# A change to a kernel

A Trainium2 kernel in raw Bass. Each change is traced through the code before it is run; then its result is given, and at the end why.

## The inputs

From the reference program:

~~~python
D_MODEL = 1024
BATCH = 1
SEQ = 1024
DEPTH = 1
RET_HEADS = 4
RET_DK = 128
RET_DV = 256
RET_CHUNK = 128
NSA_HEADS = 8
NSA_KV_GROUPS = 2
NSA_GROUP_HEADS = NSA_HEADS // NSA_KV_GROUPS
NSA_DK = 64
CMP_BLOCK = 32
CMP_STRIDE = 16
CMP_HIDDEN = 256
SEL_BLOCK = 64
SEL_TOPK = 8
WINDOW = 512
D_FF = 2816
CONV_W = 3
EPS = 1e-6
NEG = -1e30
FORCE = 1e9
IN_SIZES = (RET_HEADS * RET_DK, RET_HEADS * RET_DK, RET_HEADS * RET_DV, RET_HEADS * RET_DV,
            NSA_HEADS * NSA_DK,
            NSA_KV_GROUPS * NSA_DK, NSA_KV_GROUPS * NSA_DK, NSA_KV_GROUPS * NSA_DK,
            NSA_KV_GROUPS * NSA_DK, NSA_KV_GROUPS * NSA_DK, NSA_KV_GROUPS * NSA_DK,
            3 * NSA_HEADS, D_MODEL, D_MODEL)
N_IN = sum(IN_SIZES)
_first_inputs = first_inputs
_narrow_inputs = first_inputs
D_MIX = D_MODEL
D_RWKV = D_MIX // 2
D_S5 = D_MIX - D_RWKV
RWKV_HEAD = 64
N_RWKV_HEADS = D_RWKV // RWKV_HEAD
LORA_W = 64
LORA_A = 64
LORA_G = 128
S5_CH = 16
S5_STATE = 64
def setup_inputs(seed=0):
    out = dict(first_inputs(seed))
    for name, value in second_inputs(seed + 1).items():
        if name != "x":
            out[name + "_2"] = value
    return out
def setup_inputs(seed=0):
    import zlib
    import numpy as np
    out = dict(_drawn_inputs(seed))
    spreads = {}
    factors = {'cmp_b1_v': 3.581,
     'b_ada_2': 8.0,
     'rw_w2_2': 8.0,
     'rw_a0_2': 8.0,
     'rw_a2_2': 4.957,
     'rw_k_k_2': 23.07,
     'rw_k_a_2': 7.902,
     'rw_lnx_w_2': 32.166,
     'rw_lnx_b_2': 200.0,
     's5_a_re_2': 64.0,
     's5_a_im_2': 64.0,
     's5_log_dt_2': 64.0,
     's5_b_re_2': 64.0,
     's5_b_im_2': 64.0,
     's5_c_re_2': 64.0,
     's5_c_im_2': 64.0,
     's5_b_glu_2': 28.746,
     's5_gain_2': 24.631}
    for name, (base, spread) in spreads.items():
        noise = np.random.default_rng([zlib.crc32(name.encode()), seed]).standard_normal(out[name].shape)
        drawn = base * np.exp(spread * noise) if base else spread * noise
        out[name] = __import__('jax').numpy.asarray(drawn.astype(out[name].dtype))
    for name, factor in factors.items():
        out[name] = (out[name] * factor).astype(out[name].dtype)
    return out
~~~

## The kernel

This version passes the check below. Parts that the changes do not touch are left out, as marked.

~~~python
from contextlib import ExitStack, contextmanager
import numpy as np
import concourse.bass as bass
from concourse import mybir
P = 128
F32 = mybir.dt.float32
F32R = mybir.dt.float32r
ACT = mybir.ActivationFunctionType
ALU = mybir.AluOpType
AX = mybir.AxisListType.X
S = 1024
D = 1024
KD = D // P
NT = S // P
HALF = 512
NH = S // HALF
FT = 2816 // P
EPS = 1e-6
RQ, RK, RV, RG, NQ = 0, 4, 8, 16, 24
KCR, VCR, KS, VS, KW, VW, GA, GB, GATE = 28, 29, 30, 31, 32, 33, 34, 42, 50
N_PROJ = 51
GATE_COL = 4352
N_GATE = 24
RET_H, RET_DK, RET_DV = 4, 128, 256
NSA_H, NSA_G, NSA_D = 8, 2, 64
NC_PAD, N_CMP = 64, 63
CMP_LEN, CMP_STRIDE, CMP_HID = 32, 16, 256
N_BLK, SEL_K = 16, 8
# ... lines 29 to 36 left out
STEP = 8
# ... lines 38 to 44 left out
    def at(self, name, kib, shape, dtype=F32):
        return self.nc.alloc_sbuf_tensor_at(name, shape, dtype, offset=ARENA + int(kib * KB))
@contextmanager
def phase(nc, names, banks=()):
    with ExitStack() as ctx:
        sems = {n: nc.alloc_semaphore(name=f"{n}_{nc.next_id()}") for n in names.split()}
# ... lines 51 to 53 left out
        nc.clear_and_free_semaphores(list(sems.values()))
        nc.all_engine_barrier()
class Steps:
    def __init__(self, eng, sem, base=0):
        self.eng, self.sem, self.base, self.n = eng, sem, base, 0
    def do(self, ins):
        self.n += 1
        ins.then_inc(self.sem, 1)
        return ins
    def wait(self):
        self.eng.wait_ge(self.sem, self.base + self.n)
    def link(self, ins):
        self.do(ins)
        self.wait()
def both(names):
    return " ".join(f"{n}{b}" for n in names.split() for b in range(2)) + " "
def repeat(eng, n, body, between=None):
    body(0)
    if between:
        between(eng)
    if n == 2:
        body(1)
    elif n > 2:
        with eng.Fori(1, n) as p:
            body(p)
def pairs(eng, n, body, between=None):
    def both_parities(p):
        for b in range(2):
            body(p, b)
# ... lines 83 to 89 stand in the diff
    names += "acc_read0 acc_read1 vector_step scalar_step stored0 stored1 loaded0 loaded1 epilogue_a0 epilogue_a1 epilogue_b0 epilogue_b1 " + extra
    names += RMS_SEMS if norm else ""
    banks = [(n, [P, NH, HALF], F32) for n in ("acc0", "acc1", "tot")[0:3 if norm else 2]]
    hi, lo = rhs
    last_unit = n_units + (1 if then is not None else 0)
    ready_units = 0 if first is None else 1
    def nth(u):
        return u // 2 + 1 - (ready_units if u % 2 == 0 else 0)
    assert then is None or n_units % 2 == 0
    with phase(nc, names, banks) as (block, s, ps):
        acc = [ps["acc0"], ps["acc1"]]
        if norm:
            norm.programs(block, s, ps["tot"], NORM_AT)
        @block.sync
        def _(sp):
            for u in range(ready_units, last_unit):
# ... lines 106 to 108 left out
                tiles, view = (KD, then) if u == n_units else (k_tiles, weight(u))
                sp.dma_start(raw[b][:, 0:tiles, :], view).then_inc(s[f"weight_loaded{b}"], 16)
        @block.gpsimd
        def _(pool):
            for u in range(ready_units, last_unit):
                b = u % 2
                tiles = KD if u == n_units else k_tiles
                pool.wait_ge(s[f"weight_loaded{b}"], 16 * nth(u))
                if u >= 2:
                    pool.wait_ge(s[f"products_done{b}"], u // 2)
                pool_high(nc, w_hi[b][:, 0:tiles, :], raw[b][:, 0:tiles, :], mem.one).then_inc(s[f"hi_done{b}"], 1)
                pool.wait_ge(s[f"hi_done{b}"], nth(u))
                nc.gpsimd.tensor_tensor(w_lo[b][:, 0:tiles, :], raw[b][:, 0:tiles, :], w_hi[b][:, 0:tiles, :],
# ... lines 122 to 127 stand in the diff
                b = u % 2
                if u >= ready_units:
                    pe.wait_ge(s[f"split_done{b}"], nth(u))
                if u >= 2:
                    pe.wait_ge(s[f"acc_read{b}"], u // 2)
                ready = (lambda k: norm.ready(pe, k)) if norm and u == 0 else None
                three_pass(nc, acc[b], w_hi[b], w_lo[b], hi, lo, k_tiles, ready=ready).then_inc(s[f"products_done{b}"], 1)
        epilogue(block, s, acc, ps)
def pool_high(nc, out, x, one):
    return nc.gpsimd.tensor_tensor(out, x, one.unsqueeze(2).broadcast_to(x.shape), ALU.mult)
def three_pass(nc, acc, w_hi, w_lo, hi, lo, k_tiles, w_cols=slice(0, P), ready=None):
    last = None
    for k in range(k_tiles):
        if ready:
            ready(k)
        last = tile_products(nc, acc, w_hi, w_lo, hi, lo, k, k_tiles, w_cols)
    return last
def tile_products(nc, acc, w_hi, w_lo, hi, lo, k, k_tiles, w_cols=slice(0, P), halves=NH):
    for i, (w, x) in enumerate(((w_hi, hi), (w_hi, lo), (w_lo, hi))):
        for t in range(halves):
            last = nc.tensor.matmul(acc[:, t, :], w[:, k, w_cols], x[:, k, t * HALF:(t + 1) * HALF],
                                    start=(k == 0 and i == 0), stop=(k == k_tiles - 1 and i == 2))
# ... lines 150 to 154 left out
PRM = {}
# ... lines 156 to 161 left out
ADA = 256
# ... lines 163 to 170 left out
class FirstTiles:
    def __init__(self, nc, mem, env, ins, gain):
        self.nc, self.env, self.ins = nc, env, ins
# ... lines 174 to 179 left out
        self.rows = [mem.at(f"prm_rows{r}", 193 + 0.5 * r, [P, P]) for r in range(PRM_ROWS)]
# ... lines 181 to 184 left out
    def load_identity(self, sp, s):
        sp.dma_start(self.env["ident"][:], self.ins["k_ident"]).then_inc(s["const_loaded"], 16)
# ... lines 187 to 191 left out
    def act_part(self, act, s, halves):
        nc, env, stats = self.nc, self.env, self.stats
        def square(i):
            act.wait_ge(s[f"x_in{i}"], 16)
            if i >= 2:
                act.wait_ge(s["inverted"], i - 1)
            nc.scalar.activation(self.square[i % 2][:], self.xin[i][:], ACT.Square, accum_out=stats[:, 0, i:i + 1]).then_inc(s["squared"], 1)
        def root(i):
            act.wait_ge(s["inverted"], i + 1)
# ... lines 201 to 205 left out
        def high(i):
# ... lines 207 to 218 left out
    def dve_part(self, dve, s, normed, rows_ps):
        nc, env, stats = self.nc, self.env, self.stats
        steps = Steps(dve, s["start_step"])
        def inverse(i):
            dve.wait_ge(s["squared"], i + 1)
            steps.link(nc.vector.tensor_scalar(stats[:, 1, i:i + 1], stats[:, 0, i:i + 1], 1.0 / D, EPS, ALU.mult, ALU.add))
            nc.vector.reciprocal(stats[:, 1, i:i + 1], stats[:, 1, i:i + 1]).then_inc(s["inverted"], 1)
        def diagonal(i):
# ... lines 227 to 231 left out
            nc.vector.tensor_scalar(self.diag[i % 2][:], env["ident"][:], stats[:, 2, i:i + 1], None, ALU.mult).then_inc(s["diag_done"], 1)
# ... lines 233 to 243 left out
        def low(i):
            c = slice(i * P, (i + 1) * P)
            dve.wait_ge(s["hi_done"], i + 1)
            nc.vector.tensor_tensor(env["lo"][:, :, c], self.mid[i % 2][:], env["hi"][:, :, c], ALU.subtract).then_inc(s["lo_done"], 1)
# ... lines 248 to 263 left out
    def turn_raw(self, pe, s, halves, i):
        nc, ident = self.nc, self.env["ident"]
# ... lines 266 to 284 left out
    def turn_rows(self, pe, s, rows_ps):
        nc, ident = self.nc, self.env["ident"]
# ... lines 287 to 292 left out
def rms_programs(nc, mem, env, block, s, tot, name, at, tails, act_middle=None, ready_sums=None):
    xT, ones, ident = env["xT"], env["ones"], env["ident"]
# ... lines 295 to 326 left out
        steps = Steps(dve, s["norm_step"])
# ... lines 328 to 347 left out
class SplitNorm:
    pool_unit = 1
    def __init__(self, nc, mem, env, name, gain=None, scale=None, shift=None, sums=None):
        self.nc, self.mem, self.env, self.name, self.gain, self.scale, self.shift = nc, mem, env, name, gain, scale, shift
        self.sums = sums
    def programs(self, block, s, tot, at, act_middle=None):
        nc, prm, xT, gain, scale, shift = self.nc, self.env["prm"], self.env["xT"], self.gain, self.scale, self.shift
        hi = self.env["hi"]
# ... lines 356 to 379 left out
    def first_low(self, dve):
        nc, hi, lo = self.nc, self.env["hi"], self.env["lo"]
# ... lines 382 to 384 left out
    def pool_part(self, pool):
        nc, hi, lo = self.nc, self.env["hi"], self.env["lo"]
# ... lines 387 to 394 left out
class TwoNorms(SplitNorm):
    def programs(self, block, s, tot, other, at):
        nc, prm, xT, hi = self.nc, self.env["prm"], self.env["xT"], self.env["hi"]
        ones, ident = self.env["ones"], self.env["ident"]
# ... lines 399 to 403 left out
        first, second = compact[:, 0:NT], compact[:, NT:2 * NT]
# ... lines 405 to 460 left out
def norm_out(nc, mem, env, name, gain, out, sums):
    xT, prm, ident, ones = env["xT"], env["prm"], env["ident"], env["ones"]
    diag = [mem.at(f"{name}_diag{k}", 104 + 0.5 * k, [P, P]) for k in range(KD)]
    compact = mem.at(f"{name}_compact", 110, [P, NT])
    rows = [mem.at(f"{name}_rows{i}", 128 + 4 * i, [P, D]) for i in range(NT)]
    o = out.rearrange("a (i p) d -> (a i) p d", p=P)
    TURNS = 3
    banks = [("tot", [P, HALF], F32)] + [(f"turn{b}", [P, KD, P], F32) for b in range(TURNS)]
# ... lines 469 to 513 left out
def residual_gemm(nc, mem, env, name, weight, rhs, k_tiles, first, sums, xsave, gate=None, norm=None):
    xT, prm = env["xT"], env["prm"]
    sq = mem.at(f"{name}_sq", 202.5, [P, S])
    def epilogue(block, s, acc, ps):
# ... lines 518 to 550 left out
    gemm(nc, mem, name, KD, k_tiles, weight, rhs, epilogue, extra="square_done sum_done x_kept " + (norm.SEMS if norm else ""), first=first,
         norm=norm)
# ... lines 553 to 560 left out
    first = list(range(FT))
# ... lines 562 to 583 left out
def feed_forward(nc, mem, env, name, up, down, kind, norm, sums, spill, xsave, gate=None, w_ada=None):
    xT, prm, ident, ones = env["xT"], env["prm"], env["ident"], env["ones"]
# ... lines 586 to 1060 left out
            steps = Steps(dve, s["vector_step"])
# ... lines 1062 to 1271 left out
def projections_and_retention(nc, mem, env, w_in, projT, Y, s5d, N_, selT, ocmp, then, ins):
    prm, ident, hi, lo = env["prm"], env["ident"], env["hi"], env["lo"]
    N = len(PROJ_UNITS)
# ... lines 1275 to 1279 left out
    at = 104
# ... lines 1281 to 1288 left out
    on = [mem.at(f"ret_on{q}", 183 + q, [P, RET_DV]) for q in range(2)]
# ... lines 1290 to 1299 left out
    rows = mem.at("s5_rows", 172, [GP, 3, P])
# ... lines 1301 to 1330 left out
    bias = mem.at("cmp_bias", 190, [P, NSA_H, NC_PAD])
# ... lines 1332 to 1334 left out
    before = mem.at("cmp_before", 196, [P, N_BLK, N_BLK])
# ... lines 1336 to 1339 left out
    small = mem.at("cmp_small", 206.3125, [P, 4, NSA_H])
# ... lines 1341 to 1353 left out
    banks = [("acc0", [P, NH, HALF], F32), ("acc1", [P, NH, HALF], F32), ("tot", [P, NH, HALF], F32), ("turn", [P, HALF], F32), ("s5", [P, HALF], F32)]
    with phase(nc, names, banks) as (block, s, ps):
# ... lines 1356 to 1373 left out
        sc = side[:].rearrange("p (h c) -> p h c", c=NC_PAD)
# ... lines 1375 to 1506 left out
            def split(u):
                b = u % 2
                pool.wait_ge(s[f"weight_loaded{b}"], 16 * (u // 2 + 1))
                if u >= 2:
                    pool.wait_ge(s[f"products_done{b}"], u // 2)
                pool_high(nc, w_hi[b][:], raw[b][:], mem.one).then_inc(s[f"weight_high{b}"], 1)
                pool.wait_ge(s[f"weight_high{b}"], u // 2 + 1)
                nc.gpsimd.tensor_tensor(w_lo[b][:], raw[b][:], w_hi[b][:], ALU.subtract).then_inc(s[f"weight_split{b}"], 1)
# ... lines 1515 to 1870 left out
        def _(dve):
            steps = Steps(dve, s["vector_step"])
# ... lines 1873 to 1992 left out
            def s5_input_factors():
                wide = lambda v: v.unsqueeze(2).broadcast_to([P, GP, S5_C])
                t0, t1 = (x[:, :, 0:S5_C] for x in ct)
# ... lines 1996 to 2002 left out
            def s5_inputs(q):
# ... lines 2004 to 2011 left out
                t0, t1 = (x[:, :, 0:STEP, :] for x in tmp)
# ... lines 2013 to 2062 left out
            def s5_turns(known):
# ... lines 2064 to 2066 left out
                t0, t1 = (x[:, :, 0:n] for x in ct)
# ... lines 2068 to 2096 left out
            def copy_gates():
                nc.vector.memset(pg[:], 0.0).then_inc(s["pg_cleared"], 1)
                dve.wait_ge(s["gates_turned"], 1)
                nc.vector.tensor_copy(N_["gates"][:], gate_ps).then_inc(s["gates_copied"], 1)
            wide = [P, NSA_H, NC_PAD]
            def tile_softmax(i):
                dve.wait_ge(s["scores_done"], i + 1)
                dve.wait_ge(s["bias_in"], 16 * (i + 1))
                tt(e[:], sc, bias[:], ALU.add).then_inc(s["scores_taken"], 1)
                dve.wait_ge(s["scores_taken"], i + 1)
                steps.link(nc.vector.tensor_reduce(small[:, 0, :], e[:], AX, ALU.max))
                tt(e[:], e[:], small[:, 0, :].unsqueeze(2).broadcast_to(wide), ALU.subtract).then_inc(s["exp_in"], 1)
                dve.wait_ge(s["exp_done"], i + 1)
# ... lines 2110 to 2140 left out
            def tile_output(i):
                dve.wait_ge(s["o_done"], i + 1)
                if i > 0:
                    dve.wait_ge(s["o_stored"], 16 * i)
                gates = N_["gates"][:, i, 0:NSA_H].unsqueeze(2).broadcast_to([P, NSA_H, NSA_D])
                tt(o_tile[:].rearrange("p (h d) -> p h d", d=NSA_D), side[:].rearrange("p (h d) -> p h d", d=NSA_D),
                   gates, ALU.mult).then_inc(s["o_taken"], 1)
            def copy_values(n):
# ... lines 2149 to 2152 left out
                dst = (N_["vs"], N_["vw"])[j]
                nc.vector.tensor_copy(dst[:, 4 * half:4 * half + 4, :].rearrange("p i c -> p (i c)"), side[:]).then_inc(s["vrow_copied"], 1)
# ... lines 2155 to 2217 left out
class SplitTiles:
    pool_unit = 1
    def __init__(self, nc, x, hi, lo):
        self.nc, self.x, self.hi, self.lo = nc, x, hi, lo
    def programs(self, block, s, tot, at):
        nc, x, hi, lo = self.nc, self.x, self.hi, self.lo
# ... lines 2224 to 2229 left out
        def _(dve):
            for k in range(KD):
                dve.wait_ge(s["hi_done"], k + 1)
                nc.vector.tensor_tensor(lo[:, k, :], x(k), hi[:, k, :], ALU.subtract).then_inc(s["lo_done"], 1)
# ... lines 2234 to 2237 left out
def load_queries(nc, sp, qh, projT, selT, ins, h, sem):
    sp.dma_start(qh[0:NSA_D], projT[h * NSA_D + NQ * P:(h + 1) * NSA_D + NQ * P, :]).then_inc(sem, 16)
    sp.dma_start(qh[NSA_D:NSA_D + N_BLK], selT[h // 4 * N_BLK:(h // 4 + 1) * N_BLK, :]).then_inc(sem, 16)
    sp.dma_start(qh[NSA_D + N_BLK:NSA_D + N_KROWS], ins["k_alibi"][h]).then_inc(sem, 16)
def split_queries(nc, steps, one, qh, q_high, q_low):
    low, blk = slice(0, NSA_D), slice(NSA_D, NSA_D + N_KROWS)
    for half in (low, slice(NSA_D, P)):
        steps.link(nc.gpsimd.tensor_tensor(q_high[half], qh[low], one[low].broadcast_to([NSA_D, S]), ALU.mult))
# ... lines 2246 to 2252 stand in the diff
        self.N, self.projT, self.selT, self.ins = N, projT, selT, ins
        self.one = mem.one
        self.raw = [mem.at(f"nsa_kraw{j}", 168 + 8 * j, [P, NSA_G, S]) for j in range(2)]
    def programs(self, block, s, tot, at):
        super().programs(block, s, tot, at)
        nc, N, raw, projT, ins = self.nc, self.N, self.raw, self.projT, self.ins
        rows = NSA_D + N_KROWS
        low = slice(0, NSA_D)
        @block.gpsimd
        def _(pool):
            for j, t in enumerate((KS, KW)):
# ... lines 2264 to 2270 stand in the diff
        @block.scalar
        def _(act):
            act.wait_ge(s["lo_done"], KD)
            for j, (both_parts, blk) in enumerate(((N["ks_both"], N["ks_blk"]), (N["kw_both"], N["kw_blk"]))):
                act.wait_ge(s["keys_in"], 64)
                nc.scalar.activation(both_parts[low], raw[j][low], ACT.Copy).then_inc(s["keys_high"], 1)
                nc.scalar.activation(blk[0:rows], raw[j][0:rows], ACT.Copy).then_inc(s["keys_rest"], 1)
        @block.vector
        def _(dve):
            for j, both_parts in enumerate((N["ks_both"], N["kw_both"])):
                dve.wait_ge(s["keys_high"], j + 1)
                nc.vector.tensor_tensor(both_parts[NSA_D:P], raw[j][low], both_parts[low], ALU.subtract).then_inc(s["keys_rest"], 1)
    def pool_part(self, pool):
        N, s = self.N, self.s
# ... lines 2285 to 2291 stand in the diff
        ks_blk=mem.at("nsa_ks_blk", 144, [P, NSA_G, S], F32R),
        kw_both=mem.at("nsa_kw_both", 152, [P, NSA_G, S], F32R),
        kw_blk=mem.at("nsa_kw_blk", 160, [P, NSA_G, S], F32R),
        vs=mem.at("nsa_vs", 36, [P, NT, P]),
        vw=mem.at("nsa_vw", 187, [P, NT, P]),
        gates=mem.at("nsa_gates", 205.5625, [P, NT, N_GATE]),
# ... lines 2298 to 2322 stand in the diff
    NG = len(GROUPS)
    before.append(NG)
    with phase(nc, names, banks) as (block, s, ps):
        def groups_of(j, parity=None):
            return [n for n in range(before[j], before[j + 1]) if parity is None or n % 2 == parity]
# ... lines 2328 to 2469 stand in the diff
            for j in range(NJ):
                if j + 1 < NJ:
# ... lines 2472 to 2482 stand in the diff
        mbuf = mem.at(f"{name}_other", 200, [P, S])
    st = [mem.at(f"{name}_stage{b}", (128 if store is not None else 92) + 4 * b, [P, S]) for b in range(2)]
    halves = lambda x: x.rearrange("p (h t) -> p h t", h=NH)
    def epilogue(block, s, acc, ps):
        @block.scalar
        def _(act):
            def body(p, b):
                u = 2 * p + b
                act.wait_ge(s[f"acc_read{b}"], p)
                act.dma_start(gbuf[b][:], gate[bass.ds(u * P, P), :]).then_inc(s[f"loaded{b}"], 16)
                act.wait_ge(s[f"loaded{b}"], 16 * p + 16)
                nc.scalar.activation(gbuf[b][:], gbuf[b][:], ACT.Sigmoid).then_inc(s[f"epilogue_a{b}"], 1)
                if store is not None:
                    act.wait_ge(s[f"acc_read{b}"], p + 1)
                    act.dma_start(store[bass.ds(u * P, P), :], st[b][:]).then_inc(s[f"stored{b}"], 16)
                else:
                    act.wait_ge(s["merged"], u)
                    act.dma_start(mbuf[:], other[bass.ds(u * P, P), :]).then_inc(s[f"stored{b}"], 16)
            pairs(act, KD, body)
            for b in range(2):
                act.wait_ge(s[f"stored{b}"], 16 * (KD // 2))
        @block.vector
        def _(dve):
            def body(p, b):
                u = 2 * p + b
                dve.wait_ge(s[f"products_done{b}"], p + 1)
                if store is not None:
                    dve.wait_ge(s[f"stored{b}"], 16 * p)
                dve.wait_ge(s[f"epilogue_a{b}"], p + 1)
                nc.vector.tensor_tensor(halves(st[b][:]), acc[b][:], halves(gbuf[b][:]), ALU.mult).then_inc(s[f"acc_read{b}"], 1)
                if store is None:
                    m_hi, m_lo = split
                    tile = lambda x: x[:, bass.ds(u, 1), :].rearrange("p k t -> p (k t)")
                    dve.wait_ge(s[f"acc_read{b}"], p + 1)
                    dve.wait_ge(s[f"stored{b}"], 16 * p + 16)
                    nc.vector.tensor_tensor(st[b][:], st[b][:], mbuf[:], ALU.add).then_inc(s["merged"], 1)
                    dve.wait_ge(s["merged"], u + 1)
                    nc.vector.tensor_scalar(tile(m_hi), st[b][:], 1.0, None, ALU.mult).then_inc(s[f"epilogue_b{b}"], 1)
                    dve.wait_ge(s[f"epilogue_b{b}"], p + 1)
                    nc.vector.tensor_tensor(tile(m_lo), st[b][:], tile(m_hi), ALU.subtract).then_inc(s["vector_step"], 1)
                    dve.wait_ge(s["vector_step"], u + 1)
            pairs(dve, KD, body)
    return epilogue
# ... lines 2526 to 2550 left out
    at, count = {}, {b: 0 for b in RWKV_BANKS}
# ... lines 2552 to 2624 left out
def rwkv(nc, mem, env, zT, rw, ins, then, channel):
    prm, ident, hi, lo, xT = env["prm"], env["ident"], env["hi"], env["lo"], env["xT"]
    T, NL = RWKV_TILES, RWKV_LEVELS
    at = rwkv_bank_uses()
    GT, H, ST, eyew = (mem.at(f"rw_{n}", 4 * i, [P, 16, L]) for i, n in enumerate(("GT", "H", "ST", "eyew")))
    rh = mem.at("rw_rh", 16, [P, S])
    Y = [mem.at(f"rw_y{b}", 20 + 4 * b, [P, S]) for b in range(2)]
# ... lines 2632 to 2653 left out
    rows = [slice(0, L), slice(L, P)]
# ... lines 2655 to 2660 left out
    banks = [(n, [P, 2, HALF], F32) for n in "XWPQ"]
    with phase(nc, names, banks) as (block, s, ps):
        X, W, PB, QB = (ps[n] for n in "XWPQ")
        def free(eng, b, *key):
            if at[(b, *key)] > 0:
                eng.wait_ge(s[f"read_{b}"], at[(b, *key)])
# ... lines 2667 to 2691 left out
        def _(pe):
# ... lines 2693 to 2890 left out
            def gates(f):
# ... lines 2892 to 3064 left out
                nc.scalar.activation(tile_of(hi, f), Y[f % 2][:], ACT.Copy).then_inc(s["high"], 1)
# ... lines 3066 to 3132 left out
            steps = Steps(pool, s["pool_step"])
# ... lines 3134 to 3186 left out
            nc.gpsimd.tensor_tensor(w_lo[:], raw[:], w_hi[:], ALU.subtract).then_inc(s["weight_split"], 1)
# ... lines 3188 to 3190 left out
            st = Steps(dve, s["vector_step"])
# ... lines 3192 to 3396 left out
def projections2_and_s5(nc, mem, env, w_in2, proj2T, uperm, yperm, xsave, gated, gate_rs, s5d, sums, rw, ins):
    prm, hi, lo, xT = env["prm"], env["hi"], env["lo"], env["xT"]
    units = list(range(UU, N_PROJ2)) + [ZLO, ZG] + list(range(ZLO))
    opened = {ZLO: rw["lora"], ZG: rw["glo"]}
    N, NU, NG = N_PROJ2 + 4, N_PROJ2 - UU, 4
# ... lines 3402 to 3433 left out
    norm = TwoNorms(nc, mem, env, "norm_mix2", gain=PRM["norm_final"], scale=ADA + 8, shift=ADA, sums=sums)
# ... lines 3435 to 3442 left out
    banks = [("acc0", [P, NH, HALF], F32), ("acc1", [P, NH, HALF], F32), ("tot", [P, NH, HALF], F32), ("zy", [P, NH, HALF], F32)]
    with phase(nc, names, banks) as (block, s, ps):
# ... lines 3445 to 3487 left out
        def _(pool):
            def split(u):
                b = u % 2
                pool.wait_ge(s[f"weight_loaded{b}"], 16 * (u // 2 + 1))
                if u >= 2:
                    pool.wait_ge(s[f"products_done{b}"], u // 2)
                n = tiles_of(u)
                pool_high(nc, w_hi[b][:, 0:n, :], raw[b][:, 0:n, :], mem.one).then_inc(s[f"weight_high{b}"], 1)
                pool.wait_ge(s[f"weight_high{b}"], u // 2 + 1)
                nc.gpsimd.tensor_tensor(w_lo[b][:, 0:n, :], raw[b][:, 0:n, :], w_hi[b][:, 0:n, :], ALU.subtract).then_inc(s[f"weight_split{b}"], 1)
# ... lines 3498 to 3545 left out
                nc.tensor.transpose(tot[0:NT, 1, 0:P], compact[:], env["ident"][:]).then_inc(s["gate_turned"], 1)
# ... lines 3547 to 3549 left out
                    last = nc.tensor.matmul(tot[:, h, c:c + P], env["ident"][0:NT, i:i + 1].broadcast_to([NT, P]), row[:], start=True, stop=True)
# ... lines 3551 to 3580 left out
        def _(act):
            rows = yperm.rearrange("(g o c) j m -> o j c g m", o=2, c=S5_C)
            def store(u):
# ... lines 3584 to 3587 left out
                if u < NU:
                    nc.scalar.activation(permuted(b, 0), in_chunks(b, 0), ACT.Copy).then_inc(s[f"acc_half{b}"], 1)
                    dst = uperm.rearrange("r j m -> r (j m)")[u * P:(u + 1) * P, :]
                else:
                    if u == NU:
                        act.wait_ge(s["rest_done"], 1)
                    dst = opened.get(t, stage[b])[:]
                    nc.scalar.activation(dst.rearrange("p (h t) -> p h t", h=NH), acc[b][:], ACT.Identity,
                                         scale=rest[:, t:t + 1]).then_inc(s[f"acc_half{b}"], 1)
                    dst = proj2T[t * P:(t + 1) * P, :]
# ... lines 3598 to 3613 left out
            def gate(u):
# ... lines 3615 to 3662 left out
        def _(dve):
            steps = Steps(dve, s["vector_step"])
# ... lines 3665 to 3746 left out
            nc.vector.reciprocal(compact[:], compact[:]).then_inc(s["gate_inverse"], 1)
            read(N - 1)
class GatedTiles:
    SEMS = "x_back0 x_back1 gated_scaled "
    pool_unit = 1
    def __init__(self, nc, mem, env, gated, gate_rs, xsave):
        self.nc, self.env, self.gated, self.gate_rs, self.xsave = nc, env, gated, gate_rs, xsave
# ... lines 3754 to 3758 left out
    def programs(self, block, s, tot, at):
        nc, prm, hi, lo, zz, rs, xT = self.nc, self.env["prm"], self.env["hi"], self.env["lo"], self.zz, self.rs, self.env["xT"]
# ... lines 3761 to 3769 left out
        def _(dve):
            for k in range(4):
# ... lines 3772 to 3775 left out
                nc.vector.tensor_tensor(lo[:, 4 + k, :], zz[:, k, :], hi[:, 4 + k, :], ALU.subtract).then_inc(s["lo_done"], 1)
# ... lines 3777 to 3839 left out
def build(nc, ins, out):
    mem = Memory(nc)
    env = dict(
        xT=mem.at("xT", 0, [P, KD, S]),
        prm=mem.at("prm", 32, [P, PRM_COLS]),
        ident=mem.at("ident", 34, [P, P]),
        ones=mem.at("ones", 35, [P, P]),
        hi=mem.at("h_hi", 40, [P, KD, S], F32R),
        lo=mem.at("h_lo", 72, [P, KD, S], F32R),
    )
    mem.one = env["ones"][:, 0:1]
    mem.weights = [[mem.at(f"{n}{b}", at + 4 * b, [P, KD, P], F32 if n == "raw" else F32R) for b in range(2)]
                   for n, at in (("raw", 104), ("whi", 112), ("wlo", 120))]
    h = (env["hi"], env["lo"])
    scratch = lambda name, shape: nc.dram_tensor(name, shape, F32, kind="Internal").ap()
    projT = scratch("projT", [N_PROJ * P, S])
    proj2T = scratch("proj2T", [N_PROJ2 * P, S])
    yaT = scratch("yaT", [D, S])
    ocmp = scratch("ocmp", [P, NT, NSA_H * NSA_D])
    selT = scratch("selT", [NSA_G * N_BLK, S])
# ... lines 3860 to 3866 left out
    s5d = dict(vin=scratch("s5_vin", [P, GP, 2, P]), wc=scratch("s5_wc", [P, 2, GP, STEP + 1, S5_C]),
               tab=scratch("s5_tab", [P, 3, GP, NCK]), kall=scratch("s5_kall", [S5_C, S5_G, STEP, S5_C]))
    w_in = ins["w_in"].rearrange("a (k p) n -> (a p) k n", p=P)
# ... lines 3870 to 3879 stand in the diff
         gated_epilogue(nc, mem, "nsa_out", projT[GB * P:(GB + KD) * P, :], other=yaT, split=merged), extra="merged ", first=0, then=columns(ins["w_out"], KD)(0))
    sums, sums_g = (mem.at(f"square_sums{i}", (36, 202.5)[i], [P, S]) for i in range(2))
    residual_gemm(nc, mem, env, "mix_out", columns(ins["w_out"], KD), merged, KD, 0, sums, xmid)
    up = ins["w_up"].rearrange("a (k p) n -> (a p) k n", p=P)
    rows = lambda w: (lambda f: w.rearrange("a (f p) n -> f (a p) n", p=P)[f])
# ... lines 3885 to 3892 left out
    residual_gemm(nc, mem, env, "mix2_out", columns(ins["w_out_2"], KD), h, KD, 0, sums, xmid, gate=ADA + 16, norm=channel)
    up2 = [ins[n].rearrange("a (k p) n -> (a p) k n", p=P) for n in ("ffn_w_gate_2", "ffn_w_up_2")]
    feed_forward(nc, mem, env, "ffn2", lambda i, f: up2[i][:, :, f * P:f * P + P], rows(ins["ffn_w_down_2"]), "silu",
                 (None, ADA + 32, ADA + 24), [(None, sums)], spill, xmid, gate=ADA + 40)
# ... lines 3897 to 3909 left out
~~~

## The check

Each version is built for the chip and then run in the instruction-level simulator with its race detector on. The run must end, and the outputs must be finite and agree with the reference within bounds. A version can fail by a data race, a semaphore race, a deadlock, NaN or inf, wrong values, a read of memory that it has not written, or a refusal by the build. The simulator fills memory that was never written with NaN and refuses most reads of bytes that still belong to an earlier tile.

## Change 1, to the kernel above

~~~diff
--- before.py
+++ after.py
@@ -83,7 +83,7 @@
     repeat(eng, n // 2, both_parities, between)
     if n % 2:
         body(n // 2, 0)
-def gemm(nc, mem, name, n_units, k_tiles, weight, rhs, epilogue, extra="", norm=None, first=None, then=None):
+def gemm(nc, mem, name, n_units, k_tiles, weight, rhs, epilogue, extra="", norm=None, first=None, then=None, after=None):
     order = (1, 0) if first == 1 else (0, 1)
     raw, w_hi, w_lo = ([x[b] for b in order] for x in mem.weights)
     names = "weight_loaded0 weight_loaded1 hi_done0 hi_done1 split_done0 split_done1 products_done0 products_done1 "
@@ -122,6 +122,8 @@
                                         ALU.subtract).then_inc(s[f"split_done{b}"], 1)
                 if norm and u == norm.pool_unit:
                     norm.pool_part(pool)
+            if after:
+                after(pool)
         @block.tensor
         def _(pe):
             for u in range(n_units):
@@ -2246,7 +2248,7 @@
     steps.link(nc.gpsimd.tensor_tensor(q_low[blk], qh[blk], one[blk].broadcast_to([N_KROWS, S]), ALU.mult))
     return nc.gpsimd.tensor_tensor(q_low[low], qh[low], q_high[low], ALU.subtract)
 class SplitTilesAndKeys(SplitTiles):
-    SEMS = "keys_in keys_high keys_rest edges_in query_in query_step query_split "
+    SEMS = "keys_in keys_high keys_rest edges_in query_in query_step query_split second_in second_step second_split "
     pool_unit = 5
     def __init__(self, nc, mem, x, hi, lo, N, projT, selT, ins):
         super().__init__(nc, x, hi, lo)
@@ -2264,7 +2266,7 @@
                 k = projT[t * P:(t + 1) * P, :].rearrange("(g d) t -> d g t", d=NSA_D)
                 pool.dma_start(raw[j][low], k).then_inc(s["keys_in"], 16)
                 pool.dma_start(raw[j][NSA_D:rows], ins[("k_krows", "k_wrows")[j]]).then_inc(s["keys_in"], 16)
-            load_queries(nc, pool, N["qh"][0], projT, self.selT, ins, 0, s["query_in"])
+            load_queries(nc, pool, N["qh"], projT, self.selT, ins, 0, s["query_in"])
             pool.dma_start(N["edges"][:], ins["k_edges"]).then_inc(s["edges_in"], 16)
             pool.dma_start(N["eye"][:], ins["k_ident"]).then_inc(s["edges_in"], 16)
             pool.wait_ge(s["edges_in"], 32)
@@ -2285,7 +2287,15 @@
         pool.wait_ge(s["query_in"], 48)
         pool.wait_ge(s["keys_rest"], 4)
         steps = Steps(pool, s["query_step"])
-        split_queries(self.nc, steps, self.one, N["qh"][0], N["q_high"][0], N["q_low"][0]).then_inc(s["query_split"], 1)
+        split_queries(self.nc, steps, self.one, N["qh"], N["q_high"][0][0], N["q_low"][0][0]).then_inc(s["query_split"], 1)
+        load_queries(self.nc, pool, N["q_raw"][0][1], self.projT, self.selT, self.ins, 1, s["second_in"])
+    def second_queries(self, pool):
+        N, s = self.N, self.s
+        pool.wait_ge(s["query_split"], 1)
+        pool.wait_ge(s["second_in"], 48)
+        steps = Steps(pool, s["second_step"])
+        split_queries(self.nc, steps, self.one, N["q_raw"][0][1], N["q_high"][0][1], N["q_low"][0][1]).then_inc(s["second_split"], 1)
+        pool.wait_ge(s["second_split"], 1)
 def nsa_buffers(mem):
     return dict(
         ks_both=mem.at("nsa_ks_both", 136, [P, NSA_G, S], F32R),
@@ -2298,25 +2308,28 @@
         edges=mem.at("nsa_edges", 184, [P, 2 * P], F32R),
         eye=mem.at("nsa_eye", 185, [P, P], F32R),
         o=mem.at("nsa_o", 56, [P, NT, NSA_H * NSA_D]),
-        qh=[mem.at(f"att_q{b}", (200, 128)[b], [P, S]) for b in range(2)],
-        q_high=[mem.at(f"att_q_high{b}", 168 + 4 * b, [P, S], F32R) for b in range(2)],
-        q_low=[mem.at(f"att_q_low{b}", 176 + 4 * b, [P, S], F32R) for b in range(2)],
+        qh=mem.at("att_q", 200, [P, S]),
+        q_high=[[mem.at(f"att_q_high{e}{b}", at + 4 * b, [P, S], F32R) for b in range(2)] for e, at in enumerate((168, 88))],
+        q_low=[[mem.at(f"att_q_low{e}{b}", at + 4 * b, [P, S], F32R) for b in range(2)] for e, at in enumerate((176, 96))],
+        q_raw=[[mem.at(f"att_q_raw{e}{b}", at + 4 * b, [P, S]) for b in range(2)] for e, at in enumerate((176, 96))],
     )
 def nsa_attend(nc, mem, env, N, projT, selT, ocmp, then, ins):
     ident, hi, lo = env["ident"], env["hi"], env["lo"]
-    qh, q_high, q_low = N["qh"], N["q_high"], N["q_low"]
-    prob = [mem.at(f"att_prob{r}", 108 + 8 * r, [P, S]) for r in range(2)]
-    probT = [mem.at(f"att_probT{r}", 124 + 8 * r, [P, NT, P]) for r in range(2)]
-    small = [mem.at(f"att_small{r}", 204 + 0.5 * r, [P, 4]) for r in range(2)]
+    q_raw, q_high, q_low = N["q_raw"], N["q_high"], N["q_low"]
+    prob = [mem.at(f"att_prob{b}", 108 + 8 * b, [P, S]) for b in range(2)]
+    probT = [mem.at(f"att_probT{i}", at, [P, NT, P]) for i, at in enumerate((124, 132, 192, 196))]
+    small = [mem.at(f"att_small{b}", 204 + 0.5 * b, [P, 4]) for b in range(2)]
     raw, w_hi, w_lo = (x[0][:, 0:4, :] for x in mem.weights)
-    names = both("q_in q_split scores_done max_done exp_done inverted scaled grouped group_copied o_done o_read") + "o_in0 o_in1 o_in2 o_in3 o_in4 o_in5 o_in6 o_in7 vector_step pool_step weight_loaded weight_high weight_split"
-    banks = [(f"sc{r}", [P, S], F32) for r in range(2)] + [(f"{n}{r}", [P, HALF], F32) for n in ("pt", "ob") for r in range(2)]
-    JOBS = [(h, i, r) for h in range(NSA_H) for i in range(NT) for r in range(2)]
-    NJ, PER_HEAD = len(JOBS), 2 * NT
+    NP = NSA_H // 2
+    names = both("scores_done max_done exp_done inverted scaled grouped group_copied o_done o_read q_in q_split")
+    names += "o_in0 o_in1 o_in2 o_in3 o_in4 o_in5 o_in6 o_in7 vector_step pool_step weight_loaded weight_high weight_split"
+    banks = [(f"sc{b}", [P, S], F32) for b in range(2)] + [(f"{n}{b}", [P, HALF], F32) for n in ("pt", "ob") for b in range(2)]
+    JOBS = [(p, b, i, r) for p in range(NP) for i in range(NT) for r in range(2) for b in range(2)]
+    NJ, PER_PAIR = len(JOBS), 4 * NT
     first = lambda i, r: 0 if r == 0 else max(0, i - WINDOW // P)
     tiles = lambda i, r: i + 1 - first(i, r)
     GROUPS, before = [], []
-    for j, (h, i, r) in enumerate(JOBS):
+    for j, (p, b, i, r) in enumerate(JOBS):
         before.append(len(GROUPS))
         for g in range(-(-tiles(i, r) // 4)):
             GROUPS.append((j, 4 * g, min(4, tiles(i, r) - 4 * g)))
@@ -2328,142 +2341,143 @@
         @block.sync
         def _(sp):
             sp.dma_start(raw, then).then_inc(s["weight_loaded"], 16)
-            for h in range(1, NSA_H):
-                p, b = divmod(h, 2)
-                before_it = p - 1 + b
-                if before_it > 0:
-                    sp.wait_ge(s[f"q_split{b}"], before_it)
-                load_queries(nc, sp, qh[b], projT, selT, ins, h, s[f"q_in{b}"])
-                if h == 1:
+            for p in range(1, NP):
+                for b in range(2):
+                    if p > 1:
+                        sp.wait_ge(s[f"q_split{b}"], p - 1)
+                        sp.wait_ge(s[f"scores_done{b}"], PER_PAIR // 2 * (p - 1))
+                    load_queries(nc, sp, q_raw[p % 2][b], projT, selT, ins, 2 * p + b, s[f"q_in{b}"])
+                if p == 1:
                     for i in range(NT):
                         sp.dma_start(N["o"][:, i, :], ocmp[:, i, :]).then_inc(s[f"o_in{i}"], 16)
         @block.gpsimd
         def _(pool):
             steps = Steps(pool, s["pool_step"])
-            def split(h):
-                p, b = divmod(h, 2)
-                pool.wait_ge(s[f"q_in{b}"], 48 * (p + b))
-                if p > 0:
-                    pool.wait_ge(s["scores_done1"], NT * (h - 1))
-                split_queries(nc, steps, mem.one, qh[b], q_high[b], q_low[b]).then_inc(s[f"q_split{b}"], 1)
-            split(1)
+            def split(p, b):
+                pool.wait_ge(s[f"q_in{b}"], 48 * p)
+                if p > 1:
+                    pool.wait_ge(s[f"scores_done{b}"], PER_PAIR // 2 * (p - 1))
+                split_queries(nc, steps, mem.one, q_raw[p % 2][b], q_high[p % 2][b], q_low[p % 2][b]).then_inc(s[f"q_split{b}"], 1)
             pool.wait_ge(s["weight_loaded"], 16)
             pool_high(nc, w_hi, raw, mem.one).then_inc(s["weight_high"], 1)
             pool.wait_ge(s["weight_high"], 1)
             nc.gpsimd.tensor_tensor(w_lo, raw, w_hi, ALU.subtract).then_inc(s["weight_split"], 1)
-            for h in range(2, NSA_H):
-                split(h)
+            for p in range(1, NP):
+                for b in range(2):
+                    split(p, b)
         @block.tensor
         def _(pe):
             def scores(j):
-                h, i, r = JOBS[j]
-                p, b = divmod(h, 2)
-                if i == 0 and h > 0:
-                    pe.wait_ge(s[f"q_split{b}"], p + b)
-                pe.wait_ge(s[f"exp_done{r}"], j // 2)
+                p, b, i, r = JOBS[j]
+                if i == 0 and r == 0 and p > 0:
+                    pe.wait_ge(s[f"q_split{b}"], p)
+                pe.wait_ge(s[f"exp_done{b}"], j // 2)
                 n, f, rows = tiles(i, r) * P, first(i, r) * P, NSA_D + N_KROWS
                 both_parts, high = (N["ks_both"], N["ks_blk"]) if r == 0 else (N["kw_both"], N["kw_blk"])
                 q = slice(i * P, (i + 1) * P)
                 for c in range(0, n, HALF):
                     w = min(HALF, n - c)
-                    out, k = ps[f"sc{r}"][:, c:c + w], slice(f + c, f + c + w)
+                    out, k = ps[f"sc{b}"][:, c:c + w], slice(f + c, f + c + w)
                     edge, diagonal = n > WINDOW and r == 1 and c == 0, c + w == n
-                    nc.tensor.matmul(out, q_low[b][0:rows, q], high[0:rows, p // 2, k], start=True, stop=False, skip_group_check=True)
-                    last = nc.tensor.matmul(out, q_high[b][:, q], both_parts[:, p // 2, k], start=False, stop=not (edge or diagonal), skip_group_check=True)
+                    nc.tensor.matmul(out, q_low[p % 2][b][0:rows, q], high[0:rows, p // 2, k], start=True, stop=False, skip_group_check=True)
+                    last = nc.tensor.matmul(out, q_high[p % 2][b][:, q], both_parts[:, p // 2, k], start=False, stop=not (edge or diagonal), skip_group_check=True)
                     if edge:
                         last = nc.tensor.matmul(out[:, 0:P], N["eye"][:], N["edges"][:, P:2 * P], start=False, stop=True, skip_group_check=True)
                     if diagonal:
                         last = nc.tensor.matmul(out[:, w - P:w], N["eye"][:], N["edges"][:, 0:P], start=False, stop=True, skip_group_check=True)
-                last.then_inc(s[f"scores_done{r}"], 1)
+                last.then_inc(s[f"scores_done{b}"], 1)
             def turns(j):
-                r = JOBS[j][2]
-                pe.wait_ge(s[f"scaled{r}"], j // 2 + 1)
+                b = j % 2
+                pe.wait_ge(s[f"scaled{b}"], j // 2 + 1)
                 for n in groups_of(j):
                     _, t0, nt = GROUPS[n]
                     pe.wait_ge(s[f"group_copied{n % 2}"], n // 2)
                     for t in range(nt):
-                        last = nc.tensor.transpose(ps[f"pt{n % 2}"][:, t * P:(t + 1) * P], prob[r][:, (t0 + t) * P:(t0 + t + 1) * P], ident[:])
+                        last = nc.tensor.transpose(ps[f"pt{n % 2}"][:, t * P:(t + 1) * P], prob[b][:, (t0 + t) * P:(t0 + t + 1) * P], ident[:])
                     last.then_inc(s[f"grouped{n % 2}"], 1)
-            def values(j):
-                h, i, r = JOBS[j]
-                p, b = divmod(h, 2)
-                for n in groups_of(j):
+            def values(m):
+                p, _, i, r = JOBS[2 * m]
+                for n in groups_of(2 * m) + groups_of(2 * m + 1):
                     pe.wait_ge(s[f"group_copied{n % 2}"], n // 2 + 1)
-                out = ps[f"ob{i % 2}"][b * NSA_D:(b + 1) * NSA_D, 0:P]
+                out = [ps[f"ob{i % 2}"][b * NSA_D:(b + 1) * NSA_D, 0:P] for b in range(2)]
                 if r == 0:
-                    if h == 0:
+                    if p == 0:
                         pe.wait_ge(s[f"o_in{i}"], 16)
-                    pe.wait_ge(s[f"o_read{i % 2}"], h * (NT // 2) + i // 2)
-                    nc.tensor.matmul(out, N["o"][:, i, h * NSA_D:(h + 1) * NSA_D], ident[:], start=True, stop=False)
+                    pe.wait_ge(s[f"o_read{i % 2}"], p * (NT // 2) + i // 2)
+                    for b in range(2):
+                        h = 2 * p + b
+                        nc.tensor.matmul(out[b], N["o"][:, i, h * NSA_D:(h + 1) * NSA_D], ident[:], start=True, stop=False)
                 v = N["vs"] if r == 0 else N["vw"]
                 cols = slice(p // 2 * NSA_D, (p // 2 + 1) * NSA_D)
                 for t in range(tiles(i, r)):
-                    last = nc.tensor.matmul(out, v[:, first(i, r) + t, cols], probT[r][:, t, :],
-                                            start=False, stop=(r == 1 and t == tiles(i, r) - 1))
-                last.then_inc(s[f"o_done{r}"], 1)
+                    end = t == tiles(i, r) - 1
+                    for b in range(2):
+                        last = nc.tensor.matmul(out[b], v[:, first(i, r) + t, cols], probT[(2 * m + b) % 4][:, t, :],
+                                                start=False, stop=(r == 1 and end))
+                        if end:
+                            last.then_inc(s[f"o_done{b}"], 1)
             scores(0)
             scores(1)
             for j in range(NJ):
                 if j + 2 < NJ:
                     scores(j + 2)
                 turns(j)
-                if j > 0:
-                    values(j - 1)
-            values(NJ - 1)
+                if j > 1 and j % 2 == 0:
+                    values(j // 2 - 1)
+            values(NJ // 2 - 1)
         def copy_group(eng, n, op):
             j, t0, nt = GROUPS[n]
-            r = JOBS[j][2]
             eng.wait_ge(s[f"grouped{n % 2}"], n // 2 + 1)
-            if j >= 2:
-                eng.wait_ge(s[f"o_done{r}"], j // 2)
-            dst = probT[r][:, t0:t0 + nt, :].rearrange("p t c -> p (t c)")
+            if j >= 4:
+                eng.wait_ge(s[f"o_done{j % 2}"], j // 2 - 1)
+            dst = probT[j % 4][:, t0:t0 + nt, :].rearrange("p t c -> p (t c)")
             op(dst, ps[f"pt{n % 2}"][:, 0:nt * P]).then_inc(s[f"group_copied{n % 2}"], 1)
         @block.scalar
         def _(act):
             def exps(j):
-                h, i, r = JOBS[j]
-                act.wait_ge(s[f"max_done{r}"], j // 2 + 1)
+                p, b, i, r = JOBS[j]
+                act.wait_ge(s[f"max_done{b}"], j // 2 + 1)
                 if j >= 2:
                     n = before[j - 1] - 1
                     act.wait_ge(s[f"grouped{n % 2}"], n // 2 + 1)
                 n = tiles(i, r) * P
-                nc.scalar.activation(prob[r][:, 0:n], ps[f"sc{r}"][:, 0:n], ACT.Exp, bias=small[r][:, 0:1],
-                                     accum_out=small[r][:, 1:2]).then_inc(s[f"exp_done{r}"], 1)
+                nc.scalar.activation(prob[b][:, 0:n], ps[f"sc{b}"][:, 0:n], ACT.Exp, bias=small[b][:, 0:1],
+                                     accum_out=small[b][:, 1:2]).then_inc(s[f"exp_done{b}"], 1)
             exps(0)
             exps(1)
             for j in range(NJ):
-                for n in groups_of(j, 0):
+                for n in groups_of(j):
                     copy_group(act, n, lambda o, x: nc.scalar.activation(o, x, ACT.Copy))
                 if j + 2 < NJ:
                     exps(j + 2)
         @block.vector
         def _(dve):
             def maxima(j):
-                h, i, r = JOBS[j]
-                dve.wait_ge(s[f"scores_done{r}"], j // 2 + 1)
-                dve.wait_ge(s[f"exp_done{r}"], j // 2)
-                nc.vector.tensor_reduce(small[r][:, 0:1], ps[f"sc{r}"][:, 0:tiles(i, r) * P], AX, ALU.max, negate=True).then_inc(s[f"max_done{r}"], 1)
+                p, b, i, r = JOBS[j]
+                dve.wait_ge(s[f"scores_done{b}"], j // 2 + 1)
+                dve.wait_ge(s[f"exp_done{b}"], j // 2)
+                nc.vector.tensor_reduce(small[b][:, 0:1], ps[f"sc{b}"][:, 0:tiles(i, r) * P], AX, ALU.max, negate=True).then_inc(s[f"max_done{b}"], 1)
             steps = Steps(dve, s["vector_step"])
             def weight(j):
-                h, i, r = JOBS[j]
-                dve.wait_ge(s[f"exp_done{r}"], j // 2 + 1)
-                dve.wait_ge(s[f"scaled{r}"], j // 2)
-                nc.vector.reciprocal(small[r][:, 2:3], small[r][:, 1:2]).then_inc(s[f"inverted{r}"], 1)
-                gate = (1 + r) * NSA_H + h
+                p, b, i, r = JOBS[j]
+                dve.wait_ge(s[f"exp_done{b}"], j // 2 + 1)
+                dve.wait_ge(s[f"scaled{b}"], j // 2)
+                nc.vector.reciprocal(small[b][:, 2:3], small[b][:, 1:2]).then_inc(s[f"inverted{b}"], 1)
+                gate = (1 + r) * NSA_H + 2 * p + b
                 n = tiles(i, r) * P
-                dve.wait_ge(s[f"inverted{r}"], j // 2 + 1)
-                nc.vector.tensor_scalar(prob[r][:, 0:n], prob[r][:, 0:n], small[r][:, 2:3], N["gates"][:, i, gate:gate + 1],
-                                        ALU.mult, ALU.mult).then_inc(s[f"scaled{r}"], 1)
-            def output(j):
-                h, i, r = JOBS[j]
-                p, b = divmod(h, 2)
+                dve.wait_ge(s[f"inverted{b}"], j // 2 + 1)
+                nc.vector.tensor_scalar(prob[b][:, 0:n], prob[b][:, 0:n], small[b][:, 2:3], N["gates"][:, i, gate:gate + 1],
+                                        ALU.mult, ALU.mult).then_inc(s[f"scaled{b}"], 1)
+            def output(m):
+                p, _, i, r = JOBS[2 * m]
                 if r == 0:
                     return
-                dve.wait_ge(s["o_done1"], j // 2 + 1)
-                rows, c = slice(b * NSA_D, (b + 1) * NSA_D), slice(i * P, (i + 1) * P)
-                out = ps[f"ob{i % 2}"][rows, 0:P]
-                steps.link(nc.vector.tensor_copy(hi[rows, p, c], out))
-                nc.vector.tensor_tensor(lo[rows, p, c], out, hi[rows, p, c], ALU.subtract).then_inc(s[f"o_read{i % 2}"], 1)
+                for b in range(2):
+                    dve.wait_ge(s[f"o_done{b}"], m + 1)
+                c = slice(i * P, (i + 1) * P)
+                out = ps[f"ob{i % 2}"][:, 0:P]
+                steps.link(nc.vector.tensor_copy(hi[:, p, c], out))
+                nc.vector.tensor_tensor(lo[:, p, c], out, hi[:, p, c], ALU.subtract).then_inc(s[f"o_read{i % 2}"], 1)
             maxima(0)
             maxima(1)
             weight(0)
@@ -2472,11 +2486,9 @@
                     weight(j + 1)
                 if j + 2 < NJ:
                     maxima(j + 2)
-                for n in groups_of(j, 1):
-                    copy_group(dve, n, lambda o, x: nc.vector.tensor_copy(o, x))
-                if j > 0:
-                    output(j - 1)
-            output(NJ - 1)
+                if j > 2 and j % 2 == 1:
+                    output((j - 3) // 2)
+            output(NJ // 2 - 1)
 def gated_epilogue(nc, mem, name, gate, store=None, other=None, split=None):
     gbuf = [mem.at(f"{name}_gate{b}", 192 + 4 * b, [P, S]) for b in range(2)]
     if store is None:
@@ -3870,10 +3882,10 @@
     Y = [mem.at(f"ret_Y{h}", 136 + 8 * h, [P, 2, S]) for h in range(RET_H)]
     N = nsa_buffers(mem)
     projections_and_retention(nc, mem, env, w_in, projT, Y, s5d, N, selT, ocmp, columns(ins["w_ret_o"], KD)(0), ins)
+    keys = SplitTilesAndKeys(nc, mem, lambda k: Y[k // 2][:, k % 2, :], env["hi"], env["lo"], N, projT, selT, ins)
     gemm(nc, mem, "ret_out", KD, KD, columns(ins["w_ret_o"], KD), h,
-         gated_epilogue(nc, mem, "ret_out", projT[GA * P:(GA + KD) * P, :], store=yaT),
-         norm=SplitTilesAndKeys(nc, mem, lambda k: Y[k // 2][:, k % 2, :], env["hi"], env["lo"], N, projT, selT, ins), first=1,
-         extra=SplitTilesAndKeys.SEMS)
+         gated_epilogue(nc, mem, "ret_out", projT[GA * P:(GA + KD) * P, :], store=yaT), norm=keys, first=1,
+         extra=SplitTilesAndKeys.SEMS, after=keys.second_queries)
     nsa_attend(nc, mem, env, N, projT, selT, ocmp, columns(ins["w_nsa_o"], 4)(0), ins)
     merged = (mem.at("merged_hi", 128, [P, KD, S], F32R), mem.at("merged_lo", 160, [P, KD, S], F32R))
     gemm(nc, mem, "nsa_out", KD, 4, columns(ins["w_nsa_o"], 4), h,
~~~

### Trace

1. Hunks in order.
- `gemm` gains `after`, called on the gpsimd queue after its unit loop.
- `SEMS` gains `second_in second_step second_split`.
- `load_queries` for head 0 targets the single `qh` at 200.
- `pool_part` splits head 0 into `[0][0]` and starts loading head 1 into `q_raw[0][1]`. `second_queries` splits it.
- `nsa_buffers`: `q_high` at 168/172 and 88/92; `q_low` and `q_raw` both at 176/180 and 96/100.
- `nsa_attend`: jobs become (p, i, r, b), `probT` has four slots at 124, 132, 192, 196, score banks go by b, and both heads' values interleave in one `ob` bank. ACT does all group copies, and `output` takes 128 partitions.
- `build` names `keys` and passes `after`.

2. `after` placement. `if after: after(pool)` sits at the depth of the `for u` loop, so it runs once after unit 7. `pool_unit = 5`, so `pool_part` comes earlier. `self.s` is already used by `pool_part`; `ins`, `projT` and `selT` are set in the constructor.

3. Head 1's load in `ret_out`. `q_raw[0][1]` covers 180..184, inside `nsa_kraw1` (176..184). Can it overwrite keys still being read? `pool.wait_ge(s["keys_rest"], 4)` precedes the issue. Four increments are two ACT `blk` copies and two DVE subtracts, and each subtract waited on `keys_high`. All reads of both raws are therefore finished. The split beside it writes 168..172 and 176..180, which is disjoint from 180..184.

4. `second_queries`. `second_in` reaches 48 only when all three DMAs have landed. `q_high[0][1]` at 172..176 is old `nsa_kraw0`, free by step 3. A fresh `Steps` on `second_step` starts at zero and has its own semaphore. The last subtract is waited by `second_split` at 1, so it ends before the phase does.

5. The alias of `q_raw` and `q_low`. In `split_queries` the two high writes read `qh[low]` and are linked. Then `q_low[blk]` is multiplied in place by one and linked. The last instruction subtracts in place on partitions 0..63. Is any raw value destroyed before use? Both high halves are taken before the low half changes, and the `blk` rows are disjoint. Each in-place instruction reads and writes the same element at 4 bytes. The second high write crosses partitions, but its output is 64..127 of another buffer, and the link's wait covers the core-to-core ordering the Trainium skill's GPSIMD page asks for.

6. Space in the attend phase. `lo` is 72..104 with 4 KiB a tile; heads write only `lo[:, p, c]`, p 0..3, which is 72..88. `q_high[1]` is 88..96 and `q_low[1]` is 96..104. `hi` 0..3 is 40..56 and `o` is 56..72. Weights use 104..106, 112..114 and 120..122; `prob` is 108..112 and 116..120. `probT` slots are 124..128, 132..136, 192..196, 196..200. `vw` is 187..191, `small` starts at 204 and `gates` at 205.5625. No printed buffer collides.

7. SP and pool query loops. `PER_PAIR` = 32 and j = 32p + 4i + 2r + b, so each parity has 16 jobs a pair.
- p=1: loads into 96 and 100 with no wait; the previous phase owned them and has ended.
- p=2: waits `q_split{b}` ≥ 1 and `scores_done{b}` ≥ 16, so pair 0 has finished reading `q_low[0][b]` before raw lands there. Pool waits `q_in` ≥ 96 and the same 16 before writing `q_high[0][b]`.
- p=3: waits 2 and 32, when pair 1 is finished with slot 1.
`q_in` cannot run ahead of pool's wait, since `q_split` ≥ p-1 comes first. PE waits `q_split{b}` ≥ p at j = 32p + b; pair 0's splits finished in the phase before.

8. Score banks. `exp_done{b}` ≥ j//2 covers job j-2 on `sc{b}`. Maxima waits the same count before replacing the bias. Exp(j) overwrites `prob[b]` after the last group of j-2 (`before[j-1] - 1`), and its accumulator overwrites `small` column 1 only after `max_done`. DVE issued that maximum after `weight(j-2)` had waited on `inverted`. That closes the WAR on the sum.

9. `probT`. Job j reuses slot j%4 from j-4, whose value step is m = j//2-2. `o_done{b}` counts one per m, so the needed value is j//2-1, exactly the line's number. At j=4: 1. At j=127: 62, step m=61, jobs 122 and 123. `values` reads `(2 * m + b) % 4` = j%4 and waits for both jobs' groups. The `pt` bank reuse count n//2 holds whichever engine copies.

10. PE and ACT progress. PE iteration 2 runs `scores(4)`, `turns(2)`, `values(0)`. Could ACT's copy of job 4 wait on something behind it? It needs `o_done0` ≥ 1 from `values(0)`, issued before `turns(4)`. An odd j needs `values(j//2 - 2)`, issued at PE iteration j-3. `values(m)` needs copies of 2m+1, at ACT iteration 2m+1, before PE's 2m+2. `scores(j+2)` needs exp(j), issued at ACT iteration j-2. The last in-loop call is `values(62)` at j=126, then `values(63)`. No cycle appears.

11. DVE `output`. The loop gives m=0 at j=3, m=62 at j=127, then 63. Output 1 at iteration 5 waits `o_done` ≥ 2 from PE iteration 4; that needs `scaled` of job 4, written at DVE iteration 3. `o_read{i % 2}` gets 4 increments a pair, so p*4 + i//2 is right: i=0 of pair 1 waits 4. DVE reads the bank only after both `o_done` counts, and PE reopens it only after `o_read`, so PE and DVE do not collide.

12. Two open groups in `ob`. For each (p, i), b=0 starts on partitions 0..63 and b=1 on 64..127 of one bank, then the accumulations alternate. Does the second start clear the first's bits? The PSUM page makes the zero region the bank times the quadrants written. The first group has quadrants 0 and 1, the second 2 and 3, so they are independent. These matmuls carry no `skip_group_check`; whether a check objects to two open groups in disjoint quadrants is not shown, so it stays a residual risk. Both use full 128-row operands and one engine, with different column tiles. Each group stops at r=1 on its own last t.

13. Output mapping. Head 2p+b lies at rows 64b of tile p, so one copy of `hi[:, p, c]` equals two half copies. The subtract takes one PSUM input and one SBUF input. Gate index `(1 + r) * NSA_H + 2 * p + b` and key group p//2 match h and h//4. The copy is linked before the subtract.

14. Weighing. No fault was found. The riskiest access is the raw load into `q_low`'s bytes for p=2, closed by `sp.wait_ge(s[f"scores_done{b}"], PER_PAIR // 2 * (p - 1))`. The interleaved groups are next, closed by the quadrant split. The forecast is that the version should pass.

Verdict before the run: it passes the check (chance of passing: 87 in 100).

### Result

The version passed the check. It also gave the right result on a Trainium2 chip.

## Why change 1 passed

A near version failed with a semaphore race:

~~~text
SemaphoreRace: SP (I-8084) increments semaphore 118:q_in0_8042 from 48 to 64 and is not ordered after Pool (I-8106)'s wait for it >= 48, which can be met by SP (I-8071) (incremented it to 48) and also by this update: on hardware the wait may pass after either.
~~~

From that version to this one:

~~~diff
--- before.py
+++ after.py
@@ -2345,4 +2345,5 @@
                 for b in range(2):
                     if p > 1:
+                        sp.wait_ge(s[f"q_split{b}"], p - 1)
                         sp.wait_ge(s[f"scores_done{b}"], PER_PAIR // 2 * (p - 1))
                     load_queries(nc, sp, q_raw[p % 2][b], projT, selT, ins, 2 * p + b, s[f"q_in{b}"])
~~~

The easiest place to break was the `q_in` handshake in `nsa_attend`. SP loads raw queries into `q_raw[p % 2][b]`, and each load adds 48 to `q_in{b}`. Pool waits for `48 * p` before `split(p, b)`.

The near version had only the `scores_done{b}` wait on SP. At p = 2 that wait is for 16. Sixteen increments show that PE has finished the pair 0 scores of that `b`, whose queries were split in the phase before. They say nothing about whether Pool has passed its pair 1 wait, `q_in0` >= 48. SP could therefore add to the semaphore while Pool's wait was still open. The message reports this: I-8084 takes `q_in0` from 48 to 64, unordered after Pool's I-8106 wait for >= 48. The rule: an increment that can also meet a wait must be ordered after that wait, or after the increments that the wait counts. Here it was ordered after neither.

The line `sp.wait_ge(s[f"q_split{b}"], p - 1)` supplies the order, because Pool raises `q_split{b}` only after passing that `q_in{b}` wait. At p = 3 it requires 2.

By the code, the memory reuse is covered separately. `q_raw` shares bytes with `q_low`, and `scores_done{b}` >= 16, then 32, shows PE has finished with the slot. In `ob`, the two open groups lie in different quadrants, which the Trainium skill's PSUM page makes independent.

The trace in hindsight. The forecast was right. Step 7 decided it: it found that "`q_in` cannot run ahead of pool's wait, since `q_split` ≥ p-1 comes first", which is exactly what the near version lacked. Its recounted values hold: 48 per load of a head, 16 jobs per parity in a pair, waits of 1 and 16 at p = 2, and 2 and 32 at p = 3.

Step 14 ranked the raw load into the bytes of `q_low` as riskiest, closed by the `scores_done` line. That line stood in the near version too; the failing part was the handshake.

The pass settles step 12's doubt about a check on two open groups in disjoint quadrants, and the chip's right result agrees with its quadrant argument.

To carry over. When a change moves a load's reuse wait to a later consumer, check that the loader's next increment is still ordered after the earlier wait on the same semaphore, or after the increments which that wait counts, separately from whether the buffer is free.
